# A change to a kernel

A Trainium2 kernel in Tile. Each change is traced through the code before it is run; then its result is given, and at the end why.

## The inputs

From the reference program:

~~~python
D_MODEL = 1024
BATCH = 1
SEQ = 1024
DEPTH = 1
GRID_W = 64
D_MIX = 2 * D_MODEL
SSM_HEADS = 16
SSM_HEAD_DIM = 64
D_SSM = SSM_HEADS * SSM_HEAD_DIM
SSM_GROUPS = 2
HEADS_PER_GROUP = SSM_HEADS // SSM_GROUPS
D_STATE = 128
D_CONV = 5
CHUNK = 128
CONV_DIM = D_SSM + 2 * SSM_GROUPS * D_STATE
NA_HEADS = 16
NA_HEAD_DIM = 64
D_NA = NA_HEADS * NA_HEAD_DIM
NA_MAX_ROWS = 8
NA_COLS = 16
D_FF = 4 * D_MODEL
PROJ_DIM = D_SSM + CONV_DIM + 2 * SSM_HEADS + 3 * D_NA
EPS = 1e-5
kernel_name = "hymba_ssd_natten_sqrelu_block"
_drawn_inputs = setup_inputs
def setup_inputs(seed: int = 0) -> dict:
    key = jax.random.key(seed)
    ks = jax.random.split(key, 20)
    f32 = jnp.float32
    L = DEPTH
    nrm = lambda k, shape, s: jax.random.normal(k, shape, f32) * s
    dt0 = jnp.exp(jax.random.uniform(ks[4], (L, 2, SSM_HEADS), f32, np.log(1e-3), np.log(1e-1)))
    dt_bias = dt0 + jnp.log(-jnp.expm1(-dt0))
    a_log = jnp.log(jax.random.uniform(ks[5], (L, 2, SSM_HEADS), f32, 1.0, 16.0))
    return {
        "x": jax.random.normal(ks[0], (BATCH, SEQ, D_MODEL), f32),
        "norm_mix_w": 1.0 + nrm(ks[1], (L, D_MODEL), 0.02),
        "w_in": nrm(ks[2], (L, D_MODEL, PROJ_DIM), D_MODEL ** -0.5),
        "conv_w": nrm(ks[3], (L, D_CONV, CONV_DIM), D_CONV ** -0.5),
        "conv_b": nrm(ks[6], (L, CONV_DIM), 0.02),
        "dt_bias_fwd": dt_bias[:, 0],
        "dt_bias_bwd": dt_bias[:, 1],
        "a_log_fwd": a_log[:, 0],
        "a_log_bwd": a_log[:, 1],
        "d_skip": 1.0 + nrm(ks[7], (L, SSM_HEADS), 0.02),
        "ssm_norm_w": 1.0 + nrm(ks[8], (L, D_SSM), 0.02),
        "q_norm_w": 1.0 + nrm(ks[9], (L, NA_HEAD_DIM), 0.02),
        "k_norm_w": 1.0 + nrm(ks[10], (L, NA_HEAD_DIM), 0.02),
        "rel_pos_bias": nrm(ks[11], (L, NA_HEADS, 2 * NA_MAX_ROWS - 1, 2 * NA_COLS - 1), 0.1),
        "w_out": nrm(ks[12], (L, D_MIX, D_MODEL), D_MIX ** -0.5),
        "norm_mlp_w": 1.0 + nrm(ks[13], (L, D_MODEL), 0.02),
        "w_mlp_in": nrm(ks[14], (L, D_MODEL, D_FF), D_MODEL ** -0.5),
        "w_mlp_out": nrm(ks[15], (L, D_FF, D_MODEL), D_FF ** -0.5),
    }
def setup_inputs(seed=0):
    import zlib
    import numpy as np
    out = dict(_drawn_inputs(seed))
    spreads = {}
    factors = {'norm_mix_w': 2.885,
     'conv_b': 2.881,
     'd_skip': 8.0,
     'ssm_norm_w': 5.012,
     'q_norm_w': 8.0,
     'k_norm_w': 8.0,
     'rel_pos_bias': 6.867,
     'norm_mlp_w': 3.349}
    for name, (base, spread) in spreads.items():
        noise = np.random.default_rng([zlib.crc32(name.encode()), seed]).standard_normal(out[name].shape)
        drawn = base * np.exp(spread * noise) if base else spread * noise
        out[name] = __import__('jax').numpy.asarray(drawn.astype(out[name].dtype))
    for name, factor in factors.items():
        out[name] = (out[name] * factor).astype(out[name].dtype)
    return out
~~~

## The kernel

This version passes the check below. Parts that the changes do not touch are left out, as marked.

~~~python
from contextlib import ExitStack
import numpy as np
import concourse.bass as bass
import concourse.tile as tile
from concourse import mybir
# ... lines 6 to 11 stand in the diff
PSUM = bass.MemoryType.PSUM
DRAM = bass.MemoryType.DRAM
P = 128
T = 1024
D = 1024
NT = T // P
KD = D // P
PROJ = 5664
OFF_Z, OFF_X, OFF_DT, OFF_Q, OFF_K, OFF_V = 0, 1024, 2560, 2592, 3616, 4640
DFF = 4096
EPS = 1e-5
NEG = -1.0e30
HD = 64
def shape_constants():
    i = np.arange(P)
    ident = np.eye(P, dtype=np.float32)
    tri_f = (i[:, None] <= i[None, :]).astype(np.float32)
    tri_b = (i[:, None] >= i[None, :]).astype(np.float32)
    ones = np.ones((P, P), np.float32)
    cst = np.concatenate([ident, tri_f, tri_b, ones], axis=1)
    lmask = (i[None, :] < i[:, None]).astype(np.int32)
    qi, qj = i // 8, i % 8
    r0 = np.clip(qi - 4, 0, 8)
    r = np.arange(16)
    rowok = (r[None, :] >= r0[:, None]) & (r[None, :] < r0[:, None] + 8)
    parts = []
    for blk, deltas in ((3, (-1, 0, 1)), (0, (0, 1)), (7, (-1, 0))):
        c0 = np.clip(8 * blk + qj - 8, 0, 48)
        for dl in deltas:
            c = 8 * (blk + dl) + np.arange(8)
            colok = (c[None, :] >= c0[:, None]) & (c[None, :] < c0[:, None] + 16)
            ok = rowok[:, :, None] & colok[:, None, :]
            parts.append(np.where(ok, 0.0, NEG).astype(np.float32).reshape(P, P))
    return cst, lmask, np.concatenate(parts, axis=1)
@with_exitstack
def hymba_block(
    ctx: ExitStack,
# ... lines 49 to 63 left out
    w_out,
    norm_mlp_w,
    w_mlp_in,
# ... lines 67 to 71 left out
):
    nc = tc.nc
    mul, add, sub = ALU.mult, ALU.add, ALU.subtract
    cp = ctx.enter_context(tc.tile_pool(name="cp", bufs=1))
    wp = ctx.enter_context(tc.tile_pool(name="wp", bufs=1))
    ps = ctx.enter_context(tc.tile_pool(name="ps", bufs=1, space=PSUM))
    dr = ctx.enter_context(tc.tile_pool(name="dr", bufs=1, space=DRAM))
    phase = {}
    def enter_phase(ph, i, mm, extra):
        phase["ps"] = ph.enter_context(
            tc.tile_pool(name=f"ps{i}", bufs=1, space=PSUM, reuse_waits="tile")
# ... lines 83 to 85 left out
        phase["w"] = [wp] * 3
        phase["r"] = [wp] * 2
        phase["n"] = 0
        if extra:
            wx = ph.enter_context(tc.tile_pool(name=f"wx{i}", bufs=1, reuse_waits="tile"))
            phase["w"] += [wx] * extra
            phase["r"] += [wx]
    def ps_mm(name="mm"):
        return phase["ps"].tile([P, 512], F32, tag="mm", name=name, bufs=phase["mm"])
    def ps_tp(name="tp"):
        return ps.tile([P, 512], F32, tag="tp", name=name, bufs=2)
    def ps_s(name="s"):
        return ps.tile([P, 512], F32, tag="s", name=name, bufs=2)
    def ps_v(name="v"):
        return phase["ps"].tile([P, 512], F32, tag="v", name=name, bufs=phase["v"])
    q_dr = dr.tile([8, 4, HD, T], F32, name="q_dr")
    k_dr = dr.tile([2, 2, 4, P, T], F32, name="k_dr")
    v_dr = dr.tile([NT, P, 16, 2, HD], F32, name="v_dr")
    sz_dr = dr.tile([NT, P, D], F32, name="sz_dr")
    xs_dr = dr.tile([NT, P, D], F32, name="xs_dr")
    y1_dr = dr.tile([NT, P, D], F32, name="y1_dr")
# ... lines 107 to 111 left out
    ident = cp.tile([P, P], F32, name="ident")
    half = cp.tile([P, 8], F32, name="half")
    nc.gpsimd.memset(half, -0.5)
    def load_w(view, lo_eng, n=1024):
# ... lines 116 to 119 left out
        raw = rpool.tile(
            [P, 1024], F32, tag="wraw", name="wraw", bufs=phase["r"].count(rpool)
        )
        hi = pool.tile([P, 1024], F32R, tag="wh", name="wh", bufs=nb)
        lo = pool.tile([P, 1024], F32R, tag="wl", name="wl", bufs=nb)
# ... lines 125 to 133 left out
    def load_w_nat(src, r0, nk, c0, lo_eng):
        tiles = []
        for k2 in range(nk // 2):
            v = src[r0 + 256 * k2 : r0 + 256 * (k2 + 1), c0 : c0 + 512]
            tiles.append(load_w(v.rearrange("(a p) f -> p a f", p=P), lo_eng))
        def get(k):
            hi, lo = tiles[k // 2]
            s = slice((k % 2) * 512, (k % 2) * 512 + 512)
            return hi[:, s], lo[:, s]
        return get
    def load_w_col(src, c0, n, lo_eng):
        v = src[:, c0 : c0 + n]
        hi, lo = load_w(v.rearrange("(k p) f -> p k f", p=P), lo_eng, KD * n)
        def get(k):
            s = slice(k * n, (k + 1) * n)
            return hi[:, s], lo[:, s]
        return get
    def mm3(pt, ah, al, bh, bl, first, last):
        nc.tensor.matmul(pt, lhsT=ah, rhs=bh, start=first, stop=False)
        nc.tensor.matmul(pt, lhsT=ah, rhs=bl, start=False, stop=False)
        return nc.tensor.matmul(pt, lhsT=al, rhs=bh, start=False, stop=last)
    def split_from_psum(hi, lo, src, scalar=None):
        if scalar is None:
            nc.scalar.activation(hi, src, AF.Copy)
            nc.vector.tensor_tensor(lo, src, hi.bitcast(F32), op=sub)
        else:
            nc.scalar.activation(hi, src, AF.Copy, scale=scalar)
            nc.vector.scalar_tensor_tensor(
                lo, src, scalar, hi.bitcast(F32), op0=mul, op1=sub
            )
# ... lines 164 to 168 left out
    def inv_rms(pool, ss, n, width, tag):
        r = pool.tile([P, width], F32, tag=tag, name=tag, bufs=2)
        nc.gpsimd.tensor_scalar(r, ss, 1.0 / n, EPS, op0=mul, op1=add)
        nc.gpsimd.tensor_tensor(r, r, half[:, 0:width], op=ALU.pow)
        return r
# ... lines 174 to 183 left out
    with ExitStack() as ph:
        enter_phase(ph, 1, 3, 1)
        hp = ph.enter_context(tc.tile_pool(name="hp", bufs=1))
# ... lines 187 to 200 left out
        with ExitStack() as p0:
            xp = p0.enter_context(tc.tile_pool(name="xp", bufs=2, side="right", reuse_waits="tile"))
            wb = xp.tile([P, D], F32, name="wb", bufs=1)
# ... lines 204 to 211 left out
            for t in range(NT):
                xt = xp.tile([P, D], F32, tag="xt", name="xt", bufs=6)
                xts.append(xt)
                hn = xp.tile([P, D], F32, tag="hn", name="hn", bufs=2)
                eng = nc.gpsimd if t in (2, 5) else nc.vector
# ... lines 217 to 262 left out
        def proj_col(get, m, h, pt):
            for k in range(KD):
                wh, wl = get(k)
                s = (slice(None), k, slice(h * 512, (h + 1) * 512))
                mm3(pt[0:m, :], wh, wl, hTh[s], hTl[s], k == 0, k == KD - 1)
        with ExitStack() as p1:
            qp = p1.enter_context(tc.tile_pool(name="qp", bufs=2, side="right", reuse_waits="tile"))
# ... lines 270 to 281 left out
            def decays():
                wraw = qp.tile([P, KD, 32], F32, tag="smxr", name="wraw", bufs=1)
# ... lines 284 to 343 left out
                t2 = tmp("t2")
# ... lines 345 to 375 left out
            def xbc(fts):
                todo = []
                for ft in fts:
                    eng = nc.gpsimd if ft > 7 else nc.vector
                    get = early.get(ft) or load_w_col(w_in[0], OFF_X + ft * P, P, eng)
# ... lines 381 to 396 left out
            def conv(ft, ub):
# ... lines 398 to 416 left out
                for g in range(2):
# ... lines 418 to 425 left out
                    pv = pt.rearrange("p (j f) -> p j f", j=4)
# ... lines 427 to 444 left out
            for g in range(2):
                get = load_w_nat(w_in[0], 0, KD, OFF_Z + 512 * g, nc.vector)
# ... lines 447 to 458 left out
        with ExitStack() as p2:
            qp = p2.enter_context(tc.tile_pool(name="qs", bufs=2, side="right", reuse_waits="tile"))
# ... lines 461 to 507 left out
            def gated(y1, c, g):
# ... lines 509 to 512 left out
                ss = qp.tile([P, 1], F32, tag="ss", name="ss")
# ... lines 514 to 517 left out
            def backward(c, g):
# ... lines 519 to 526 left out
                cb = pcb[:, 0:P]
                jk = pcb[:, P : 2 * P]
# ... lines 529 to 537 left out
                for q in range(2):
                    h0 = 8 * g + 4 * q
                    rb = qp.tile([P, 2, 4, P], F32, tag="rb", name="rb", bufs=2)
                    r0 = c * 16 + h0
# ... lines 542 to 561 left out
                    nc.vector.tensor_tensor(
                        gm, rb[:, 0], cb.unsqueeze(1).broadcast_to([P, 4, P]), op=mul
# ... lines 564 to 574 left out
                nc.gpsimd.tensor_tensor(h8(y1), h8(xs), hb(cf), op=mul)
                if c < NT - 1:
                    yo = carried(1, c, g)
                    nc.gpsimd.tensor_tensor(y1, y1, yo, op=add)
                nc.vector.tensor_tensor(y1, y1, pd, op=add)
                if c >= NT // 2:
                    nc.scalar.dma_start(y1_dr[c, :, g * 512 : (g + 1) * 512], y1)
                else:
                    if c > 0:
                        yf = qp.tile([P, 512], F32, tag="yo", name="yf", bufs=1)
                        nc.sync.dma_start(yf, y1_dr[c, :, g * 512 : (g + 1) * 512])
                        nc.gpsimd.tensor_tensor(y1, y1, yf, op=add)
                    gated(y1, c, g)
                if c > 0:
                    xw = qp.tile([P, 512], F32, tag="xw", name="xw", bufs=1)
                    nc.gpsimd.tensor_tensor(h8(xw), h8(xs), hb(wd[:, 1, c, hs]), op=mul)
                    decay_state(1, c, g, xw)
            def forward(c, g):
                hs = slice(8 * g, 8 * g + 8)
                gs = slice(g * 512, (g + 1) * 512)
# ... lines 595 to 598 left out
                if c >= NT // 2:
                    y1 = qp.tile([P, 512], F32, tag="y1", name="y1")
                    nc.sync.dma_start(y1, y1_dr[c, :, gs])
                    nc.gpsimd.tensor_tensor(y1, y1, yo, op=add)
                    gated(y1, c, g)
                if c < NT - 1:
# ... lines 605 to 607 left out
                    nc.gpsimd.tensor_tensor(h8(xw), h8(xs), hb(wd[:, 0, c, hs]), op=mul)
# ... lines 609 to 613 left out
            def qkv_proj(off, g):
                get = load_w_nat(w_in[0], 0, KD, off + 512 * g, nc.vector)
                for b in range(NT):
                    pt = ps_mm("pq")
                    for k in range(KD):
                        s = (slice(None), k, slice(b * P, (b + 1) * P))
                        mm3(pt, hTh[s], hTl[s], *get(k), k == 0, k == KD - 1)
                    yield b, pt, rcol[:, b : b + 1]
            def normed_split(pt, rt, w):
                qn = hp.tile([P, 512], F32, tag="qn", name="qn", bufs=2)
                nc.scalar.activation(qn, pt, AF.Square, scale=rt)
                ss = hp.tile([P, 8], F32, tag="sq", name="sq", bufs=2)
                nc.vector.tensor_reduce(ss, h8(qn), axis=mybir.AxisListType.X, op=add)
                r = inv_rms(hp, ss, HD, 8, "rq")
                nc.vector.scalar_tensor_tensor(
                    h8(qn), h8(pt), rt, hb(r), op0=mul, op1=mul
                )
                tp = ps_tp("ptq")
                for j in range(4):
                    s = slice(j * P, (j + 1) * P)
                    nc.tensor.transpose(tp[:, s], qn[:, s], ident)
                hl = hp.tile([P, 2, 512], F32R, tag="hl", name="hl", bufs=2)
                split_from_psum(hl[:, 0], hl[:, 1], tp, w)
                return hl.bitcast(F32).rearrange("f a (p t) -> f a p t", p=4)
            for g in range(2):
                ps4 = slice(4 * g, 4 * g + 4)
                for b, pt, rt in qkv_proj(OFF_Q, g):
                    hl = normed_split(pt, rt, pcol[:, 80:81])
                    s = slice(b * P, (b + 1) * P)
                    for j in range(2):
                        for a in range(2):
                            nc.scalar.dma_start(
                                q_dr[ps4, 2 * j + (a ^ j), :, s].rearrange("p d t -> d p t"),
                                hl[j * HD : (j + 1) * HD, a],
                            )
                for b, pt, rt in qkv_proj(OFF_K, g):
                    hl = normed_split(pt, rt, pcol[:, 81:82])
                    nc.scalar.dma_start(
                        k_dr[g, :, :, :, b * P : (b + 1) * P].rearrange(
                            "a p f t -> f (a p) t"
                        ),
                        hl.rearrange("f a p t -> f (a p) t"),
                    )
                for b, pt, rt in qkv_proj(OFF_V, g):
# ... lines 658 to 673 stand in the diff
        def split_na(yh, yl, y, eng):
            nc.scalar.activation(yh, y, AF.Copy)
            eng.tensor_tensor(yl, y, yh.bitcast(F32), op=sub)
        def w_out_part(part, yt):
            for f in range(4 * part + len(yt), 4 * part + 4):
                yl = yp.tile([P, T], F32R, tag="yl", name="yl", bufs=4)
                yh = yp.tile([P, T], F32R, tag="yh", name="yh", bufs=4)
                yf = yl.bitcast(F32)
                if f < 8:
                    nc.sync.dma_start(
                        yf.rearrange("p (c f) -> p c f", c=NT),
                        y_dr[:, :, f * P : (f + 1) * P].rearrange("c p f -> p c f"),
                    )
                    pts = []
                    for h in range(2):
                        pt = ps_tp("pty")
                        for j in range(4):
                            c = 4 * h + j
                            nc.tensor.transpose(
                                pt[:, j * P : (j + 1) * P], yf[:, c * P : (c + 1) * P], ident
                            )
                        pts.append(pt)
                    for h in range(2):
                        s = slice(h * 512, (h + 1) * 512)
                        split_from_psum(
                            yh[:, s], yl[:, s], pts[h], pcol[:, 72 + f : 73 + f]
                        )
                else:
                    nc.sync.dma_start(yf, na_dr[f - 8])
                    split_na(yh, yl, yf, nc.gpsimd)
                yt.append((yh, yl))
            for h, t in ((h, t) for h in range(2) for t in range(NT)):
                if t == 0:
                    get = load_w_nat(w_out[0], 512 * part, 4, 512 * h, nc.gpsimd)
                pt = ps_mm("po")
                s = slice(t * P, (t + 1) * P)
                for k in range(4):
                    yh, yl = yt[k]
                    mm3(pt, yh[:, s], yl[:, s], *get(k), k == 0, k == 3)
                d = x2[:, t, h * 512 : (h + 1) * 512]
                if part == 0:
                    nc.sync.dma_start(
                        d, x[0, t * P : (t + 1) * P, h * 512 : (h + 1) * 512]
                    )
                nc.vector.tensor_tensor(d, d, pt, op=add)
                yield
        filler = []
        done = [0]
        def fill(n=1):
            while filler and n:
                try:
                    next(filler[0])
                    n -= 1
                except StopIteration:
                    filler.pop(0)
        def load_qkv(p):
            bp = (b0, b1)[p % 2]
            q = bp.tile([P, 2, T], F32R, tag="q", name="q", bufs=1)
            nc.sync.dma_start(q.bitcast(F32), q_dr[p].rearrange("(h a) d t -> (a d) h t", h=2))
            k = bp.tile([P, 2, T], F32R, tag="k", name="k", bufs=1)
            for j in range(2):
# ... lines 735 to 741 stand in the diff
                v.bitcast(F32).rearrange("t b h e -> t b (h e)"),
                v_dr[:, :, 2 * p : 2 * p + 2].rearrange("b t h a d -> t b (h a d)"),
            )
            return q, k, kl, v
        braw = {}
        def bias_for(h):
            if h % 2 == 0:
                raw = cb.tile([P, 2, 384], F32, tag="braw", name="braw", bufs=1)
                nc.sync.dma_start(
                    raw, t2_dr[h : h + 2].rearrange("h i j k -> (i j) h k")
                )
                braw[0] = raw
            mb = cb.tile([P, 7 * P], F32, tag="mb", name="mb")
            v = braw[0][:, h % 2, :].rearrange("p (r s c) -> p s r c", s=3, c=8)
            for o, a, b in ((0, 0, 3), (3, 1, 3), (5, 0, 2)):
                s = slice(o * P, (o + b - a) * P)
                nc.gpsimd.tensor_tensor(
                    mb[:, s].rearrange("p (s r c) -> p s r c", r=16, c=8),
                    v[:, a:b],
                    nam[:, s].rearrange("p (s r c) -> p s r c", r=16, c=8),
                    op=add,
# ... lines 763 to 766 left out
        def attend(hh, mb, q, k, kl, v, yT):
            hp = slice(HD * hh, HD * hh + HD)
            nmx = ap.tile([P, 8], F32, tag="nmx", name="nmx")
            den = ap.tile([P, 8], F32, tag="den", name="den")
            pv = [ps_v("pv0"), None]
            def weigh(g):
                b0, b1 = max(g - 1, 0), min(g + 2, NT)
                for i in range(2):
                    c0, c1 = max(b0, 4 * i), min(b1, 4 * i + 4)
                    if c0 >= c1:
                        continue
                    first, last = g == 3 * i, g == 4 + 3 * i
                    if first and i:
                        pv[1] = ps_v("pv1")
                    for pt in (pth, ptl):
                        pvm = nc.tensor.matmul(
                            pv[i][:, (c0 - 4 * i) * P : (c1 - 4 * i) * P],
                            lhsT=v[:, g, hh],
                            rhs=pt[:, g, c0 - g + 1 : c1 - g + 1, :],
                            start=first and pt is pth,
                            stop=last and pt is ptl,
                            skip_group_check=True,
                        )
                    if last:
                        yo = to_grid(yT[hp], i)
                        nc.scalar.copy(yo, from_blocks(pv[i][0:HD]))
                        nc.vector.tensor_tensor(
                            yo, yo, from_blocks(pv[i][HD:P]), op=add
                        )
                return pvm
            for b in range(NT):
# ... lines 798 to 801 left out
                qs, ks = slice(b * P, (b + 1) * P), slice(g0 * P, g1 * P)
                pt = ps_s("psc")
                nc.tensor.matmul(
                    pt[:, 0:n], lhsT=q[:, hh, qs], rhs=k[:, hh, ks], start=True, stop=False
                )
                mark = nc.tensor.matmul(
                    pt[:, 0:n], lhsT=q[hp, hh, qs], rhs=kl[hp, ks], start=False, stop=True
# ... lines 809 to 811 left out
                nc.vector.tensor_tensor_reduce(
# ... lines 813 to 817 left out
                    op0=add,
                    op1=ALU.min,
                    accum_out=nmx[:, b : b + 1],
                )
                nc.scalar.activation(
# ... lines 823 to 827 left out
                    accum_out=db,
                )
                nc.vector.reciprocal(db, db)
                nc.vector.tensor_scalar(pr[:, 0:n], pr[:, 0:n], db, None, op0=mul)
                pp = ps_tp("ptp")
                for j in range(m):
                    s = slice(j * P, (j + 1) * P)
                    nc.tensor.transpose(pp[:, s], pr[:, s], ident)
# ... lines 836 to 841 left out
                split_from_psum(hi, lo, pv3)
# ... lines 843 to 847 left out
                        fill()
            weigh(NT - 3)
            weigh(NT - 2)
            return mark, weigh(NT - 1)
        filler += [w_out_part(0, []), w_out_part(1, []), w_out_part(2, [])]
        last = []
        fill(2)
        for p in range(8):
            q, k, kl, v = load_qkv(p)
            if p == 7:
                for j, tag in enumerate(("q", "k", "v")):
                    hl = b0.tile([P, 2, T], F32R, tag=tag, name="hl", bufs=1)
                    yf = hl[:, 1].bitcast(F32)
                    nc.sync.dma_start(yf, na_dr[4 + j])
                    split_na(hl[:, 0], hl[:, 1], yf, nc.gpsimd)
                    last.append((hl[:, 0], hl[:, 1]))
            yT = yt.tile([P, T], F32, tag="yT", name="yT", bufs=1)
            for hh in range(2):
                marks = attend(hh, bias_for(2 * p + hh), q, k, kl, v, yT)
# ... lines 867 to 1017 stand in the diff
                        nc.scalar.activation(c21[:, j], pt, AF.Relu)
# ... lines 1019 to 1065 stand in the diff
                    d0 = (int(n[1]) - 1) * 512
                    nc.sync.dma_start(
                        bq[u][n].rearrange("p (a d) -> p a d", a=2),
                        w_mlp_out[0][r0 : r0 + 256, d0 : d0 + 512].rearrange(
                            "(a p) d -> p a d", p=P
                        ),
                    )
            X = [ps_mm("px2") for _ in range(4)]
            Y = [ps_tp("py2"), ps_tp("py2"), ps_s("py2"), ps_s("py2")]
            if fb == 0:
                for t in range(NT):
                    nc.sync.dma_start(acc[:, t, :], x2_dr[t])
            for i in ORD:
                wa = []
# ... lines 1080 to 1086 stand in the diff
                    elif i == 4:
                        nc.vector.tensor_tensor(q["21"], q["21"], q["t2"], op=sub)
                    src = q[{1: "11", 2: "21", 3: "22", 4: "21", 5: "t1", 6: "t2", 7: "12"}[i]]
                    wa.append((a_split(fb, i, u), w_split(src, nc.gpsimd)))
                if i == 5:
                    Y = [ps_tp("pz2"), ps_tp("pz2"), ps_s("pz2"), ps_s("pz2")]
                for t in range(4):
                    pt = (X if i in (1, 6, 7, 4) else Y)[t]
                    ts = slice(t * P, t * P + P)
                    for u in range(2):
                        (ah, al), (wh, wl) = wa[u]
                        for a in range(2):
                            s = slice(a * 512 + t * P, a * 512 + t * P + P)
                            d = slice(a * 512, a * 512 + 512)
                            chain(
                                pt, ah[:, s], al[:, s], wh[:, d], wl[:, d],
                                i in (1, 2, 5) and u + a == 0, u + a == 2,
                            )
                    th, dh = {1: (0, 0), 2: (0, 0), 6: (0, 1), 3: (0, 1), 5: (1, 1), 7: (1, 1), 4: (1, 0)}[i]
                    tt = 4 * th + t
                    d = acc[:, tt, dh * 512 : (dh + 1) * 512]
                    nc.vector.tensor_tensor(d, d, pt, op=add)
                    if fb == 3 and i in (2, 7, 3, 4):
# ... lines 1110 to 1112 left out
_INS = [
# ... lines 1114 to 1127 left out
    "w_out",
    "norm_mlp_w",
    "w_mlp_in",
    "w_mlp_out",
]
def kernel(**inputs):
# ... lines 1134 to 1137 left out
    given = [(f"in_{n}_dram", np.ascontiguousarray(inputs[n])) for n in _INS]
    shaped = zip(("cst_dram", "lmask_dram", "namask_dram"), shape_constants())
    for name, a in given + list(shaped):
        arrays[name] = a
        args.append(
            nc.dram_tensor(name, a.shape, mybir.dt.from_np(a.dtype), kind="ExternalInput").ap()
        )
    args.append(nc.dram_tensor("out_0_dram", (1, T, D), F32, kind="ExternalOutput").ap())
# ... lines 1146 to 1149 left out
~~~

## The check

Each version is built for the chip and then run in the instruction-level simulator with its race detector on. The run must end, and the outputs must be finite and agree with the reference within bounds. A version can fail by a data race, a semaphore race, a deadlock, NaN or inf, wrong values, a read of memory that it has not written, or a refusal by the build. The simulator fills memory that was never written with NaN and refuses most reads of bytes that still belong to an earlier tile. Tile gives a tile its slot at its first write; tiles of one tag take their slots in the order in which the code first writes them, while other ready work may be reordered; a deadlock over slots is found when the kernel is built.

## Change 1, to the kernel above

~~~diff
--- before.py
+++ after.py
@@ -6,6 +6,7 @@
 from concourse._compat import with_exitstack
 F32 = mybir.dt.float32
 F32R = mybir.dt.float32r
+BF16 = mybir.dt.bfloat16
 I32 = mybir.dt.int32
 AF = mybir.ActivationFunctionType
 ALU = mybir.AluOpType
@@ -658,16 +659,39 @@
                     hl = hp.tile([P, 8, 2, HD], F32R, tag="hl", name="hl", bufs=2)
                     split_from_psum(hl[:, :, 0], hl[:, :, 1], h8(pt), rt)
                     nc.scalar.dma_start(v_dr[b, :, 8 * g : 8 * g + 8], hl.bitcast(F32))
+    ORD = (1, 2, 6, 5, 7, 3, 4)
+    def chain(pt, ah, al, bh, bl, first, last):
+        for a, b, f, l in ((ah, bh, first, False), (ah, bl, False, False), (al, bh, False, last)):
+            nc.tensor.matmul(pt, lhsT=a, rhs=b, start=f, stop=l, skip_group_check=True)
+    ring = {"raw": 0, "hl": 0}
+    def ring_tile(key, pools, tags, dts):
+        n = ring[key]
+        ring[key] += 1
+        pool = pools[n % len(pools)]
+        return [
+            pool.tile([P, 1024], d, tag=t, name=t, bufs=pools.count(pool))
+            for t, d in zip(tags, dts)
+        ]
+    def split_to(hl, src, eng):
+        nc.scalar.activation(hl[0], src, AF.Copy)
+        eng.tensor_tensor(hl[1], src, hl[0].bitcast(F32), op=sub)
+    x2_dr = dr.tile([NT, P, D], F32, name="x2_dr")
+    act_dr = [dr.tile([7, P, 4, 512], F32, name=f"act_dr{i}") for i in range(4)]
     x2s = ExitStack()
     x2p = x2s.enter_context(tc.tile_pool(name="x2p", bufs=1, reuse_waits="tile"))
     x2 = x2p.tile([P, NT, D], F32, name="x2")
+    b0s = ExitStack()
     with ExitStack() as ph:
         enter_phase(ph, 2, 2, 0)
-        cb, yt, b0, yp, b1, ap = (
-            ph.enter_context(
+        b0 = b0s.enter_context(
+            tc.tile_pool(name="b0", bufs=2, side="right", reuse_waits="tile")
+        )
+        pa = ExitStack()
+        yp, cb, yt, b1, ap = (
+            pa.enter_context(
                 tc.tile_pool(name=n, bufs=2, side="right", reuse_waits="tile")
             )
-            for n in ("cb", "yt", "b0", "yp", "b1", "ap")
+            for n in ("yp", "cb", "yt", "b1", "ap")
         )
         nam = cb.tile([P, 7 * P], F32, name="nam", bufs=1)
         nc.sync.dma_start(nam, namask_d)
@@ -735,7 +759,7 @@
                 nc.sync.dma_start(
                     k[j * HD : (j + 1) * HD].bitcast(F32), k_dr[p // 4, 0, p % 4].rearrange("(h d) t -> d h t", h=2)
                 )
-            kl = bp.tile([P, T], F32R, tag="kl", name="kl", bufs=1)
+            kl = bp.tile([P, 2 - p % 2, T], F32R, tag="kl", name="kl", bufs=1)[:, 0]
             nc.sync.dma_start(kl.bitcast(F32), k_dr[p // 4, 1, p % 4])
             v = bp.tile([P, NT, 2, P], F32R, tag="v", name="v", bufs=1)
             nc.sync.dma_start(
@@ -867,151 +891,164 @@
             if p < 7:
                 nc.sync.dma_start(na_dr[p], yT)
             else:
-                yh = b0.tile([P, T], F32R, tag="kl", name="yh", bufs=1)
-                yl = yp.tile([P, T], F32R, tag="yl", name="yl", bufs=4)
-                split_na(yh, yl, yT, nc.vector)
-                last.append((yh, yl))
-        filler.append(w_out_part(3, last))
+                hl = b0.tile([P, 2, T], F32R, tag="kl", name="hl", bufs=1)
+                split_na(hl[:, 0], hl[:, 1], yT, nc.vector)
+                last.append((hl[:, 0], hl[:, 1]))
         for i in (0, 1):
             with tc.issue_after(marks[i].ins):
                 fill()
         fill(-1)
-    ORD = (1, 2, 6, 5, 7, 3, 4)
-    def chain(pt, ah, al, bh, bl, first, last):
-        for a, b, f, l in ((ah, bh, first, False), (ah, bl, False, False), (al, bh, False, last)):
-            nc.tensor.matmul(pt, lhsT=a, rhs=b, start=f, stop=l, skip_group_check=True)
-    ring = {"raw": 0, "hl": 0}
-    def ring_tile(key, pools, tags, dts):
-        n = ring[key]
-        ring[key] += 1
-        pool = pools[n % len(pools)]
-        return [
-            pool.tile([P, 1024], d, tag=t, name=t, bufs=pools.count(pool))
-            for t, d in zip(tags, dts)
-        ]
-    def split_to(hl, src, eng):
-        nc.scalar.activation(hl[0], src, AF.Copy)
-        eng.tensor_tensor(hl[1], src, hl[0].bitcast(F32), op=sub)
-    x2_dr = dr.tile([NT, P, D], F32, name="x2_dr")
-    act_dr = dr.tile([4, 7, P, 4, 512], F32, name="act_dr")
+        get0 = load_w_nat(w_out[0], 1536, 4, 0, nc.gpsimd)
+        pa.close()
+        wq, hA = (
+            b0s.enter_context(tc.tile_pool(name=n, bufs=1, side="right", reuse_waits="tile"))
+            for n in ("wq", "hA")
+        )
+        hc = {}
+        def hc_tile(i, n):
+            if i in (5, 6):
+                tag = {(6, 0): "q", (6, 1): "k", (5, 0): "v", (5, 1): "kl"}[i, n]
+                return b0.tile([P, 4, 512], F32R, tag=tag, name=f"h{i}", bufs=1)
+            return hA.tile([P, 4, 512], F32R, tag=f"h{i}{n}", name=f"h{i}")
+        def side_pair(i, n):
+            t = hA.tile([P, 2, 1024], F32R, tag=f"h{i}{n}", name="wside")
+            return t[:, 0], t[:, 1]
+        for i in (1, 2, 3):
+            hc[i] = [hc_tile(i, n) for n in range(2)]
+        np_ = ph.enter_context(tc.tile_pool(name="np", bufs=2, reuse_waits="tile"))
+        wb = np_.tile([P, D], F32, name="wb2", bufs=1)
+        nc.sync.dma_start(wb, norm_mlp_w.partition_broadcast(P)[:, 0, :])
+        h1 = []
+        for k2 in range(2):
+            raw = wp.tile([P, 1024], F32, tag="wraw", name="wraw", bufs=2)
+            r0 = 1536 + 256 * k2
+            nc.sync.dma_start(
+                raw.rearrange("p (a f) -> p a f", a=2),
+                w_out[0][r0 : r0 + 256, 512:1024].rearrange("(a p) f -> p a f", p=P),
+            )
+            h1.append(side_pair(7, k2))
+            split_to(h1[k2], raw, nc.gpsimd)
+        def get1(k):
+            s = slice((k % 2) * 512, (k % 2) * 512 + 512)
+            return h1[k // 2][0][:, s], h1[k // 2][1][:, s]
+        def turned(src, i, t, tag):
+            pt = tag("ptn")
+            for j in range(4):
+                nc.tensor.transpose(pt[:, j * P : (j + 1) * P], src[:, j * P : (j + 1) * P], ident)
+            s = (slice(None), slice(None), slice(t * P, t * P + P))
+            split_from_psum(hc[i][0][s], hc[i][1][s], pt.rearrange("p (j t) -> p j t", j=4))
+        def factors(t):
+            if t < 4:
+                turned(x2[:, t, 0:512], 1, t, ps_tp)
+                turned(x2[:, t, 512:1024], 2, t, ps_s)
+                return
+            u, v = x2[:, t - 4, :], x2[:, t, :]
+            turned(v[:, 512:1024], 3, t - 4, ps_tp)
+            for o, p, q in (
+                (u[:, 0:512], v[:, 0:512], u[:, 0:512]),
+                (v[:, 0:512], v[:, 512:1024], v[:, 0:512]),
+                (v[:, 512:1024], v[:, 512:1024], u[:, 0:512]),
+                (u[:, 512:1024], u[:, 512:1024], v[:, 512:1024]),
+            ):
+                nc.vector.tensor_tensor(o, p, q, op=sub)
+        before = None
+        for t in (0, 4, 1, 5, 2, 6, 3, 7):
+            xt = x2[:, t, :]
+            for h, get in enumerate((get0, get1)):
+                pt = ps_mm("po")
+                s = slice(t * P, (t + 1) * P)
+                for k in range(4):
+                    yh, yl = last[k]
+                    mm3(pt, yh[:, s], yl[:, s], *get(k), k == 0, k == 3)
+                d = xt[:, h * 512 : (h + 1) * 512]
+                nc.vector.tensor_tensor(d, d, pt, op=add)
+            nc.sync.dma_start(x2_dr[t], xt)
+            jk = np_.tile([P, D], BF16, tag="jk", name="jk", bufs=1)
+            ss = np_.tile([P, 1], F32, tag="ss", name="ss")
+            nc.scalar.activation(jk, xt, AF.Square, accum_out=ss)
+            r = inv_rms(np_, ss, D, 1, "r0")
+            nc.vector.scalar_tensor_tensor(xt, xt, r, wb, op0=mul, op1=mul)
+            if before is not None:
+                factors(before)
+            before = t
+    raws, hls = [wp] * 2 + [wq] * 6, [wp] * 3
+    def raw_tile():
+        return ring_tile("raw", raws, ("wraw",), (F32,))[0]
+    def w_split(src, eng):
+        hl = ring_tile("hl", hls, ("wh", "wl"), (F32R, F32R))
+        split_to(hl, src, eng)
+        return hl
     with ExitStack() as ph:
         phase["ps"] = ph.enter_context(
             tc.tile_pool(name="ps3", bufs=1, space=PSUM, reuse_waits="tile")
         )
         phase["mm"] = 4
-        hq, wq, hA = (
-            ph.enter_context(tc.tile_pool(name=n, bufs=1, side="right", reuse_waits="tile"))
-            for n in ("hq", "wq", "hA")
-        )
-        raws, hls = [wp] * 2 + [wq] * 6, [wp] * 3
-        def raw_tile():
-            return ring_tile("raw", raws, ("wraw",), (F32,))[0]
-        def w_split(src, eng):
-            hl = ring_tile("hl", hls, ("wh", "wl"), (F32R, F32R))
-            split_to(hl, src, eng)
-            return hl
-        hc = {}
-        def hc_tiles(pool, i):
-            hc[i] = [
-                pool.tile([P, 4, 512], F32R, tag=f"{n}{i}", name=f"{n}{i}") for n in ("hh", "hl")
-            ]
-        for i in (1, 2, 3):
-            hc_tiles(hA, i)
-        xq = {
-            (g, th): hq.tile([P, 4, 512], F32, tag="q", name="xq", bufs=4)
-            for th in range(2)
-            for g in range(2)
-        }
-        with ExitStack() as p0:
-            np_ = p0.enter_context(tc.tile_pool(name="np", bufs=2, side="right", reuse_waits="tile"))
-            wb = np_.tile([P, D], F32, name="wb2", bufs=1)
-            nc.sync.dma_start(wb, norm_mlp_w.partition_broadcast(P)[:, 0, :])
-            for t in range(NT):
-                xt = x2[:, t, :]
-                nc.sync.dma_start(x2_dr[t], xt)
-                hn = np_.tile([P, D], F32, tag="hn", name="hn")
-                ss = np_.tile([P, 1], F32, tag="ss", name="ss")
-                nc.scalar.activation(hn, xt, AF.Square, accum_out=ss)
-                r = inv_rms(np_, ss, D, 1, "r0")
-                nc.vector.scalar_tensor_tensor(hn, xt, r, wb, op0=mul, op1=mul)
-                for g in range(2):
-                    pt = (ps_tp if g else ps_s)("ptn")
-                    for j in range(4):
-                        k = 4 * g + j
-                        nc.tensor.transpose(
-                            pt[:, j * P : (j + 1) * P], hn[:, k * P : (k + 1) * P], ident
-                        )
-                    pv = pt.rearrange("p (j t) -> p j t", j=4)
-                    s = (slice(None), slice(None), slice(t % 4 * P, t % 4 * P + P))
-                    i = {(0, 0): 1, (1, 0): 2, (1, 1): 3}.get((g, t // 4))
-                    if i:
-                        split_from_psum(hc[i][0][s], hc[i][1][s], pv)
-                    nc.scalar.copy(xq[g, t // 4][s], pv)
-        x2s.close()
-        hB = ph.enter_context(tc.tile_pool(name="hB", bufs=1, reuse_waits="tile"))
-        def h_sub(out, a, b, i, eng):
-            nc.vector.tensor_tensor(out, a, b, op=sub)
-            if i:
-                hc_tiles(hB, i)
-                split_to(hc[i], out, eng)
-        b11, b12, b21, b22 = xq[0, 0], xq[0, 1], xq[1, 0], xq[1, 1]
-        h_sub(b11, b12, b11, None, None)
-        h_sub(b12, b22, b12, None, None)
-        h_sub(b22, b22, b11, 6, nc.vector)
-        hc_tiles(hB, 5)
-        split_to(hc[5], b11, nc.gpsimd)
-        hc_tiles(hB, 7)
-        split_to(hc[7], b12, nc.vector)
-        h_sub(b21, b21, b22, 4, nc.gpsimd)
-        for fb in range(8):
-            a11, a12, a21, a22 = (raw_tile() for _ in range(4))
-            for a, kh, fh in ((a11, 0, 0), (a12, 1, 0), (a21, 0, 1), (a22, 1, 1)):
-                c0 = fb * 512 + fh * 256
-                nc.sync.dma_start(
-                    a.rearrange("p (k f) -> p k f", k=4),
-                    w_mlp_in[0][kh * 512 : (kh + 1) * 512, c0 : c0 + 256].rearrange(
-                        "(k p) f -> p k f", p=P
-                    ),
-                )
-            cA, cB, sA, sB = (
-                hq.tile([P, 2, 2, 512], F32, tag="q", name="cq", bufs=4) for _ in range(4)
-            )
-            c11, c12, c21, c22 = cA[:, 0], cA[:, 1], cB[:, 0], cB[:, 1]
-            s1, s2, s4 = sA[:, 0], sA[:, 1], sB[:, 0]
-            X = [ps_mm("px1") for _ in range(2)]
-            Y = [ps_tp("py1") for _ in range(2)]
-            Z = [ps_s("pz1") for _ in range(2)]
-            def store(i, src):
-                nc.sync.dma_start(
-                    act_dr[fb // 2, i - 1, :, 2 * (fb % 2) : 2 * (fb % 2) + 2, :], src
-                )
-            def relu2(c):
-                nc.scalar.activation(c, c, AF.Relu)
-                nc.scalar.activation(c, c, AF.Square)
-            w = {}
-            for i in ORD:
-                if i == 1:
-                    w[1] = w_split(a11, nc.gpsimd)
-                    w[2] = w_split(a12, nc.gpsimd)
-                    s1w, s2w = raw_tile(), raw_tile()
-                    nc.vector.tensor_tensor(s1w, a21, a22, op=add)
-                    nc.vector.tensor_tensor(s2w, s1w, a11, op=sub)
-                    nc.vector.tensor_tensor(a21, a11, a21, op=sub)
-                elif i == 6:
-                    w[6] = w_split(s2w, nc.gpsimd)
-                    nc.vector.tensor_tensor(a12, a12, s2w, op=sub)
-                elif i != 2:
-                    w[i] = w_split({5: s1w, 7: a21, 3: a12, 4: a22}[i], nc.gpsimd)
-                wh, wl = w[i]
+        hq = None
+        def t_factor(i):
+            hc[i] = [hc_tile(i, n) for n in range(2)]
+            for t in range(4):
+                u, v = x2[:, t, :], x2[:, t + 4, :]
+                src = {6: v[:, 512:1024], 5: u[:, 0:512], 7: v[:, 0:512], 4: u[:, 512:1024]}[i]
+                turned(src, i, t, ps_s)
+        class Block:
+            def __init__(self, fb):
+                self.fb = fb
+                self.a = {}
+                for n, kh, fh in (("11", 0, 0), ("12", 1, 0), ("21", 0, 1), ("22", 1, 1)):
+                    self.a[n] = raw_tile()
+                    c0 = fb * 512 + fh * 256
+                    nc.sync.dma_start(
+                        self.a[n].rearrange("p (k f) -> p k f", k=4),
+                        w_mlp_in[0][kh * 512 : (kh + 1) * 512, c0 : c0 + 256].rearrange(
+                            "(k p) f -> p k f", p=P
+                        ),
+                    )
+                self.X = [ps_mm("px1") for _ in range(2)]
+                self.w = {}
+            def split(self, i, hl=None):
+                a = self.a
+                if i == 6:
+                    a["s1"], a["s2"] = raw_tile(), raw_tile()
+                    nc.vector.tensor_tensor(a["s1"], a["21"], a["22"], op=add)
+                    nc.vector.tensor_tensor(a["s2"], a["s1"], a["11"], op=sub)
+                    nc.vector.tensor_tensor(a["21"], a["11"], a["21"], op=sub)
+                elif i == 3:
+                    nc.vector.tensor_tensor(a["12"], a["12"], a["s2"], op=sub)
+                src = a[{1: "11", 2: "12", 3: "12", 4: "22", 5: "s1", 6: "s2", 7: "21"}[i]]
+                if hl is None:
+                    self.w[i] = w_split(src, nc.gpsimd)
+                else:
+                    split_to(hl, src, nc.gpsimd)
+                    self.w[i] = hl
+            def product(self, i):
+                if i == 2:
+                    self.Y = [ps_tp("py1") for _ in range(2)]
+                elif i == 5:
+                    self.Y = [ps_s("pz1") for _ in range(2)]
+                self.to = self.X if i in (1, 6, 7, 4) else self.Y
+                wh, wl = self.w[i]
                 hh, hl = hc[i]
                 for j in range(2):
-                    pt = {1: X, 6: X, 7: X, 4: X, 2: Y, 5: Z, 3: Z}[i][j]
                     for k in range(4):
                         s = slice(k * 256 + j * P, k * 256 + j * P + P)
                         chain(
-                            pt, wh[:, s], wl[:, s], hh[:, k], hl[:, k],
+                            self.to[j], wh[:, s], wl[:, s], hh[:, k], hl[:, k],
                             i in (1, 2, 5) and k == 0, k == 3,
                         )
+            def tiles(self):
+                cA, cB, sA, sB = (
+                    hq.tile([P, 2, 2, 512], F32, tag="q", name="cq", bufs=4) for _ in range(4)
+                )
+                self.c = {1: cA[:, 0], 2: cA[:, 1], 3: cB[:, 0], 4: cB[:, 1]}
+                self.s = sA[:, 0], sA[:, 1], sB[:, 0]
+            def store(self, i, src):
+                nc.sync.dma_start(
+                    act_dr[self.fb // 2][i - 1, :, 2 * (self.fb % 2) : 2 * (self.fb % 2) + 2, :],
+                    src,
+                )
+            def sums(self, i):
+                c11, c12, c21, c22 = (self.c[n] for n in (1, 2, 3, 4))
+                for j, pt in enumerate(self.to):
                     if i in (1, 6, 5):
                         nc.scalar.copy({1: c11, 6: c12, 5: c22}[i][:, j], pt)
                     elif i == 4:
@@ -1019,47 +1056,92 @@
                     else:
                         c = {2: c11, 7: c22, 3: c12}[i][:, j]
                         nc.vector.tensor_tensor(c, c, pt, op=add)
+                c = {2: c11, 7: c22, 3: c12, 4: c21}.get(i)
+                if c is None:
+                    return
+                if i != 4:
+                    nc.scalar.activation(c, c, AF.Relu)
+                nc.scalar.activation(c, c, AF.Square)
+                s1, s2, s4 = self.s
                 if i == 2:
-                    relu2(c11)
-                    store(1, c11)
+                    self.store(1, c11)
                 elif i == 7:
-                    relu2(c22)
-                    store(4, c22)
+                    self.store(4, c22)
                 elif i == 3:
-                    relu2(c12)
                     nc.vector.tensor_tensor(s1, c12, c22, op=add)
-                    store(5, s1)
+                    self.store(5, s1)
                     nc.vector.tensor_tensor(s2, s1, c11, op=sub)
-                    store(6, s2)
+                    self.store(6, s2)
                     nc.vector.tensor_tensor(c12, c11, c12, op=sub)
-                    store(7, c12)
+                    self.store(7, c12)
                 elif i == 4:
-                    nc.scalar.activation(c21, c21, AF.Square)
-                    store(2, c21)
+                    self.store(2, c21)
                     nc.vector.tensor_tensor(s4, c21, s2, op=sub)
-                    store(3, s4)
+                    self.store(3, s4)
+        k0 = Block(0)
+        k0.split(1)
+        k0.split(2, side_pair(4, 0))
+        factors(3)
+        k0.product(1)
+        factors(7)
+        t_factor(6)
+        k0.product(2)
+        k1 = Block(1)
+        k1.split(1, side_pair(4, 1))
+        t_factor(5)
+        t_factor(7)
+        k1.product(1)
+        t_factor(4)
+        x2s.close()
+        hq = ph.enter_context(tc.tile_pool(name="hq", bufs=1, reuse_waits="tile"))
+        for fb in range(8):
+            kb = (k0, k1)[fb] if fb < 2 else Block(fb)
+            kb.tiles()
+            for i in ORD:
+                if i not in kb.w:
+                    kb.split(i)
+                if not (i == 1 and fb < 2 or i == 2 and fb == 0):
+                    kb.product(i)
+                elif i == 1:
+                    kb.to = kb.X
+                else:
+                    kb.to = kb.Y
+                kb.sums(i)
+    b0s.close()
     with ExitStack() as ph:
         phase["ps"] = ph.enter_context(
             tc.tile_pool(name="ps4", bufs=1, space=PSUM, reuse_waits="tile")
         )
-        ap2 = ph.enter_context(tc.tile_pool(name="ap2", bufs=1, side="right", reuse_waits="tile"))
-        wy = ph.enter_context(tc.tile_pool(name="wy", bufs=1, reuse_waits="tile"))
-        xa = ph.enter_context(tc.tile_pool(name="xa", bufs=1, reuse_waits="tile"))
+        xa, wy, ar_, a1, a3, a2, ra = (
+            ph.enter_context(tc.tile_pool(name=n, bufs=1, side="right", reuse_waits="tile"))
+            for n in ("xa", "wy", "ar", "a1", "a3", "a2", "ra")
+        )
+        rb = ph.enter_context(tc.tile_pool(name="rb", bufs=1, reuse_waits="tile"))
         acc = xa.tile([P, NT, D], F32, name="acc")
-        raws, hls = [wp] * 2 + [wy] * 10, [wp] * 3 + [wy] * 3
-        ring["raw"] = ring["hl"] = 0
+        hls[:] = [wy] * 3 + [wp] * 3
+        ring["hl"] = ring["raw"] = 0
+        raw_a = [wp] * 2 + [ra] * 4
+        raw_b = [rb] * 8
+        ahl = [a1] * 2 + [a2] * 2 + [a3] * 2
+        ring["rb"] = ring["ahl"] = 0
+        def raw_of(n):
+            if n in ("11", "21"):
+                return ring_tile("raw", raw_a, ("wraw",), (F32,))[0]
+            return ring_tile("rb", raw_b, ("wraw",), (F32,))[0]
         def a_split(fb, i, u):
-            ar = ap2.tile([P, 1024], F32, tag="ar", name="ar", bufs=4)
+            ar = ar_.tile([P, 1024], F32, tag="ar", name="ar", bufs=4)
             nc.sync.dma_start(
-                ar.rearrange("p (a t) -> p a t", a=2), act_dr[fb, i - 1, :, 2 * u : 2 * u + 2, :]
+                ar.rearrange("p (a t) -> p a t", a=2), act_dr[fb][i - 1, :, 2 * u : 2 * u + 2, :]
             )
-            hl = [ap2.tile([P, 1024], F32R, tag=n, name=n, bufs=5) for n in ("ah", "al")]
-            split_to(hl, ar, nc.vector)
-            return hl
+            pool = ahl[ring["ahl"] % 6]
+            ring["ahl"] += 1
+            t = pool.tile([P, 2, 1024], F32R, tag="ahl", name="ahl", bufs=2)
+            split_to((t[:, 0], t[:, 1]), ar, nc.vector)
+            return t[:, 0], t[:, 1]
         for fb in range(4):
             bq = []
             for u in range(2):
-                bq.append({n: raw_tile() for n in ("11", "21", "12", "22")})
+                bq.append({n: raw_of(n) for n in ("11", "21", "12", "22")})
             for n in ("11", "21", "12", "22"):
                 for u in range(2):
                     r0 = (2 * fb + u) * 512 + (int(n[0]) - 1) * 256
@@ -1080,7 +1162,7 @@
                 for u in range(2):
                     q = bq[u]
                     if i == 6:
-                        q["t1"], q["t2"] = raw_tile(), raw_tile()
+                        q["t1"], q["t2"] = raw_of("t1"), raw_of("t2")
                         nc.vector.tensor_tensor(q["t1"], q["12"], q["11"], op=sub)
                         nc.vector.tensor_tensor(q["t2"], q["22"], q["t1"], op=sub)
                         nc.vector.tensor_tensor(q["12"], q["22"], q["12"], op=sub)
~~~

### Trace

1. Hunks in order.
- Hunk 1 adds the name `BF16`.
- Hunk 2 moves `ORD`, `chain`, `ring`, `ring_tile`, `split_to` and `x2_dr` earlier, makes `act_dr` four DRAM tiles, puts `b0` in its own stack `b0s`, and puts `yp, cb, yt, b1, ap` in `pa`.
- Hunk 3 makes `kl` `[P, 2, T]` for even p and keeps half 0.
- Hunk 4 takes the last w_out part out of the filler. It fuses it with the norm and the transposes (`get0`, `get1`, `turned`, `factors`), adds pools `wq`, `hA`, `np`, lets `hc` factors 5 and 6 reuse b0's tags, and adds the class `Block` with tags `wraw`, `wh`, `wl` and PSUM tags mm, tp, s.
- Hunk 5 splits the sums, starts `k0` and `k1` before the loop over fb, and re-pools the last phase (`xa, wy, ar, a1, a2, a3, ra, rb`).
- Hunk 6 uses `raw_of` for t1 and t2.

2. Pool stacking. On the right side, `b0` lies below `pa`'s pools. `pa.close()` frees those, then `wq` and `hA` go on top of `b0`, both in `b0s`. On the left, `np` lies over `x2p` and closes with the phase; `x2s.close()` precedes `hq`; `hq` closes with its `ph` before `b0s.close()`. Every side is last in, first out.

3. Space with `np` open, in bytes per partition. `b0`: q, k, kl, v at 8192 = 32768. `wq`: 6 x 4096 = 24576. `hA`: tags h1, h2, h3, h4, h7 times two at 8192 = 81920. `wp`: 2 + 3 + 3 tiles of 4096 = 32768. `x2`: 32768. `np`: 4096 + 2048 plus small columns, about 6272. The sum is 211072 against about 212,800 (about 208 KiB usable, by the Trainium skill's page on SBUF). That leaves about 1,750 for `cp`, of which ident, half and 82 columns of pcol take about 900; the rest of `cp` is left out. It appears to fit, though it is tight. The attend phase grows by 4 KiB in `kl`; its total cannot be formed because `ap`'s tiles are left out.

4. Last w_out part. `last` holds na 4, 5, 6 in b0's q, k, v and na 7 in kl. `get0` and `get1` read rows 1536 to 2047, matching those four. `get0` takes two of wp's three wh/wl slots, and `get1` sits in h70 and h71. For p = 7, `load_qkv` uses `b1`, so b0's tags belonged to p = 6 and are reused after its reads. Closed by `bp = (b0, b1)[p % 2]`.

5. Does the loop `for t in (0, 4, 1, 5, 2, 6, 3, 7)` call factors too often? At t = 4 it runs factors(0), at t = 1 factors(4), and at t = 7 factors(3). The later explicit `factors(3)` repeats that one. It rewrites the same slices of hc[1] and hc[2] from x2[:, 3], which only factors(7) alters, and factors(7) comes later. The repeat is redundant but gives the same bytes.

6. Values of the factors. For t >= 4 the subtractions give u_lo = v_lo - u_lo, v_lo = v_hi - v_lo, v_hi = v_hi - u_lo (new), u_hi = u_hi - v_hi (new). The old `h_sub` sequence on b11, b12, b22, b21 is the same. `t_factor` takes 6, 5, 7, 4 from v_hi, u_lo, v_lo, u_hi, as before. `x2_dr[t]` is stored before the in-place norm, and a write after that read is tracked by Tile.

7. PSUM in the MLP phase. mm has 4 banks, tp 2, s 2. k0 holds two mm tiles, k1 the other two. `k0.product(2)` holds both tp banks until `sums(2)` in the loop; `t_factor` between them uses only `ps_s`. At i = 5 Y moves to ps_s after sums(2). No PSUM tile waits on a later one.

8. Side pairs. `side_pair(4, 0)` is last read in `k0.product(2)`, `side_pair(4, 1)` in `k1.product(1)`; `t_factor(4)` comes after both. `side_pair(7, n)` is last read in the t loop, before `t_factor(7)`. The tags pass on in order.

9. The raw ring. `raws = [wp] * 2 + [wq] * 6` gives 8 slots, two in wp and six in wq. No ring call precedes `k0 = Block(0)`, so ring["raw"] is 0 there.
- Block(0) takes n = 0..3: "11" and "12" in wp, "21" and "22" in wq.
- Block(1) takes n = 4..7: four more in wq.
- All eight slots are now assigned, six of six in wq and two of two in wp. Before the change a block took four and then two before the next block took any.

10. Which of these are finished when k0 reaches split(6)? In trip fb = 0, i = 1 and i = 2 are already in `kb.w`, so they allocate no raw tile. At i = 6 `kb.split(6)` runs `a["s1"], a["s2"] = raw_tile(), raw_tile()`: n = 8 and 9, and 8 % 8 = 0, 9 % 8 = 1, both wp with bufs = 2.
- The holders in wp are k0's "11" and "12". The h1 and get0 raws came earlier and are done.
- The first write of s1 is `tensor_tensor(a["s1"], a["21"], a["22"], op=add)`. It needs one wp slot.
- "11" is still read by `a["s2"] = a["s1"] - a["11"]`, which needs s1, and by `a["21"] = a["11"] - a["21"]`, which overwrites an input of the s1 add.
- "12" is still read by `a["12"] - a["s2"]` in split(3), which needs s2 and so s1.

11. Can reordering or another slot break this? Tile releases a tile only after all its accessors. The reader of "11" for s2 has a true dependence on s1, and the reader of "12" has one on s2, so neither can move ahead of the s1 write. A spare slot in wq would not serve, since n = 8 names wp; wq is full too. Does `bufs` exceed 2 in wp? `phase["r"] = [wp] * 2`, the h1 tiles say bufs=2, and `raws.count(wp)` is 2. The suspicion stands: s1 waits for a slot whose release waits for s1.

12. Remaining places. In the last phase, `raw_a` has 6 slots for "11" and "21" (4 per fb), and `raw_b` has 8 for "12", "22", t1, t2 (exactly 8 per fb), so each fb fits. The `ahl` pools give 3 x 2 tiles. The pools there total xa 32, wy 24, ar 16, a1 to a3 48, ra 16, rb 32 and wp 32 = 200 KiB, under the limit. The bf16 `jk` goes to SBUF from ScalarE, with its fp32 accumulator separate.

13. Weighing. The slot cycle of steps 9 to 11 is certain on every schedule, and it should be found when the kernel is built. Space in the parts left out is a lesser possibility of refusal. The forecast is a deadlock over the wp `wraw` slots at k0's split(6).

Verdict before the run: it deadlocks (chance of passing: 4 in 100).

### Result

The version deadlocked.

~~~text
DeadlockException: Deadlock detected!
Tile wraw_9677 (needed by I-9679, InstTensorTensor from kernel.py::1012) is waiting for a slot of tag 'wraw' (without tag= or offset=, a tile's tag is its name) of pool 'wq' (bufs=6); all of that tag's slots are held by wraw_9203, wraw_9205, wraw_9321, wraw_9323, wraw_9325, wraw_9327.
Tile wraw_9463 (needed by I-9465, InstTensorTensor from kernel.py::1012) is waiting for a slot of tag 'wraw' (without tag= or offset=, a tile's tag is its name) of pool 'wp' (bufs=2); all of that tag's slots are held by wraw_9199, wraw_9201.
If the tiles on a line above must be live at the same time, raise bufs= for their tag or give some of them another tag.
  line 1228, in kernel: with tile.TileContext(nc, schedule_with_timeline_sim=True) as tc:
~~~

## Trying a fix

Steps 9 to 11 found it: wraw_9463 is k0's s1, and wraw_9199 and wraw_9201 are k0's "11" and "12". wraw_9677 is k1's s1, stuck behind k0's "21" and "22" and k1's four loads. s1 and s2 must precede Block(1).

~~~diff
--- before.py
+++ after.py
@@ -1087,4 +1087,5 @@
         t_factor(6)
         k0.product(2)
+        k0.split(6)
         k1 = Block(1)
         k1.split(1, side_pair(4, 1))
~~~

k0's s1 and s2 become n = 4 and 5 in wq; k1's "11" and "12" take wq's last two slots. Its "21" and "22" wait in wp for k0's "11" and "12", whose readers need nothing from them. The early wh/wl pair fits the three-slot ring once get0 is finished, and space is unchanged. The main risk is a fault hidden by the deadlock, chiefly in left-out lines or the repooled last phase. Chance of passing: 82 in 100.

The patched version passed the check.

The run confirms that the deadlock is gone and that the outputs pass; the patched version was not run on a chip. The patch cures the fault. Its price is an order: the loads of `k1`'s "21" and "22" start only after `k0`'s "11" and "12" are released. The cause's "must precede Block(1)" is too strong: preceding `k1`'s third load would do. Moving only the sums out of `split(6)` could leave its wh/wl split later.

## Why change 1 failed

The rule is in the code: `ring_tile` picks the pool by call count, `pools[n % len(pools)]`, so a tile can be sent to a pool whose holders are freed only by work that needs that very tile. Before the change each block took its four and then its two tiles within one trip, before the next block took any.

On a chip. The build stops while the instructions are being ordered, so no program exists and nothing reaches a chip.

The trace in hindsight. Steps 9 to 11 decided it, and they hold. The trace did not follow `k1`'s own s1, whose wait on `wq` the message prints first; that wait hangs on the one in `wp`. Step 3's "It appears to fit" rested partly on left-out lines of `cp`; the patched version passes with the same pools, which settles that doubt and the doubled `factors(3)` of step 5. The trace named no second fault, and the run showed none.

To carry over. When a change starts the next block's loads early on a ring of slots, in one pool or several, number the ring calls in program order and check, for each later call, whether every tile that holds a slot of its tag in the pool it names is freed only by work that needs the new tile.
